# A change to a kernel

A Trainium2 kernel in raw Bass. Each change is traced through the code before it is run; then its result is given, and at the end why.

## The inputs

From the reference program:

~~~python
D_MODEL = 1024
BATCH = 1
SEQ = 2048
DEPTH = 1
CTX_LEN = 256
GRID_W = 64
D_MIX = D_MODEL
D_MLSTM = D_MIX // 2
D_HYENA = D_MIX - D_MLSTM
MLSTM_HEADS = 4
MLSTM_HEAD_DIM = D_MLSTM // MLSTM_HEADS
MLSTM_CHUNK = 64
N_GATES = 4 * MLSTM_HEADS
SHORT_CONV = 3
HYENA_ORDER = 2
FILTER_BANDS = 8
FILTER_EMB = 1 + 2 * FILTER_BANDS
FILTER_HIDDEN = 64
DECAY_TARGET = 1e-2
FAST_DECAY_PCT = 0.3
SLOW_DECAY_PCT = 1.5
MIN_DECAY = math.log(DECAY_TARGET) / SLOW_DECAY_PCT
MAX_DECAY = math.log(DECAY_TARGET) / FAST_DECAY_PCT
RMS_EPS = 1e-6
SPLIT_SIZES = [2 * D_MLSTM, D_MLSTM, D_MLSTM, D_MLSTM, N_GATES, (HYENA_ORDER + 1) * D_HYENA, D_HYENA]
D_IN = sum(SPLIT_SIZES)
kernel_name = "hybrid_mlstm_hyena_prefix_dit"
~~~

The reference program's inputs, by name, type and shape:

~~~text
x: float32 [1, 2048, 1024]
c: float32 [1, 1024]
ctx: float32 [1, 256, 1024]
c_ctx: float32 [1024]
w_mod: float32 [1, 1024, 3072]
b_mod: float32 [1, 3072]
pre_gain: float32 [1, 1024]
post_gain: float32 [1, 1024]
w_in: float32 [1, 1024, 4624]
b_gates: float32 [1, 16]
conv_qk_w: float32 [1, 3, 1024]
conv_qk_b: float32 [1, 1024]
mh_gain: float32 [1, 512]
hy_conv_w: float32 [1, 3, 1536]
hy_conv_b: float32 [1, 1536]
filt_w1: float32 [1, 17, 64]
filt_b1: float32 [1, 64]
filt_freq: float32 [1, 2, 64]
filt_w2: float32 [1, 64, 64]
filt_b2: float32 [1, 64]
filt_w3: float32 [1, 64, 1024]
filt_bias: float32 [1, 2, 512]
w_out: float32 [1, 1024, 1024]
~~~

## The kernel

This version passes the check below. Parts that the changes do not touch are left out, as marked.

~~~python
from collections import namedtuple
from contextlib import ExitStack
import math
import numpy as np
import concourse.bass as bass
from concourse import mybir
from concourse.alu_op_type import AluOpType as ALU
ACT = mybir.ActivationFunctionType
AX = mybir.AxisListType
F32 = mybir.dt.float32
F32R = mybir.dt.float32r
P = 128
D = 1024
KD = D // P
T_LAT, T_CTX = 2048, 256
T_ALL = T_CTX + T_LAT
NT_CTX, NT_LAT = T_CTX // P, T_LAT // P
NT = NT_CTX + NT_LAT
# ... lines 19 to 21 left out
CH = 512
EPS = 1e-6
SLOT = 256
N_SLOTS = 18
TILE = 512
HID = 64
HALF_T = T_LAT // 2
MAGIC = 12582912.0
TWO_PI_A = 6.28125
# ... lines 31 to 40 stand in the diff
    sb = lambda name, shape, dt=F32: ctx.enter_context(nc.sbuf_tensor(name, shape, dt))
    ps = lambda name, shape, dt=F32: ctx.enter_context(nc.psum_tensor(name, shape, dt))
    return sb, ps
def spread(src):
    return src.partition_broadcast(P)
def wait_count(engine, sem, g, per, const):
    if not isinstance(g, int):
        engine.wait_ge(sem, g * per + const)
    elif per * g + const > 0:
        engine.wait_ge(sem, per * g + const)
# ... lines 51 to 53 left out
EDGE = 2
# ... lines 55 to 57 left out
K_TILES, V_TILES, B_TILES, A_TILES = 20, NT + EDGE, 16, NT_LAT + EDGE
# ... lines 59 to 77 left out
class Opening:
    def __init__(self, nc, ctx, base):
        sem = sem_maker(nc, ctx)
        at = lambda name, shape, offset, dt=F32: nc.alloc_sbuf_tensor_at(name, shape, dt, offset=base + offset)
# ... lines 82 to 87 left out
        self.xin = at("xin", [P, T_LAT], X_AT)
        self.group_in = sem("group_in")
        self.bias_in = sem("bias_in_h")
        self.x_in = sem("x_in")
# ... lines 92 to 100 left out
    def load_x(self, sp, s, block_row):
        sp.dma_start(self.xin[:, :], s["hy"][block_row]).then_inc(self.x_in, 16)
def project(nc, d, s, svec, ident, hidden, opening):
    with ExitStack() as ctx:
        sb, ps = mem_makers(nc, ctx)
        sem = sem_maker(nc, ctx)
        stage = sb("stage", [P, 3, KD, SLOT])
        w_hi = sb("w_hi", [P, 2, KD, SLOT], F32R)
        w_lo = sb("w_lo", [P, 2, KD, SLOT], F32R)
        with nc.sbuf_tensor("mods", [P, N_MOD - 3, KD, SLOT], F32) as mods:
# ... lines 111 to 132 left out
        whole = work[:, 0:2 * TILE]
# ... lines 134 to 151 left out
        rows = [work[:, 0:D], work[:, D:2 * D]] + \
            [stage[:, 2, :, :].rearrange("p k n -> p (k n)")[:, i * D:(i + 1) * D] for i in range(2)]
        bank = [ps(f"bank{i}", [P, TILE]) for i in range(8)]
# ... lines 155 to 179 left out
        bank_free = sem("bank_free")
# ... lines 181 to 215 left out
        def _(sp):
            def load_x(j):
                src = d["ctx"][j * P:(j + 1) * P, :] if j < NT_CTX else d["x"][(j - NT_CTX) * P:(j - NT_CTX + 1) * P, :]
                sp.dma_start(rows[row_of(j)], src).then_inc(x_loaded[row_of(j)], 16)
# ... lines 220 to 229 left out
            for par in range(2):
                sp.wait_ge(mod_used, par + 1)
                sp.dma_start(stage[:, par, :, :], d["w_in"][par]).then_inc(w_loaded[par], 16)
# ... lines 233 to 238 left out
            def load_after(item, par):
                sp.wait_ge(w_hi_ready, item + 1)
                sp.wait_ge(w_lo_ready, item + 1)
                sp.dma_start(stage[:, par, :, :], d["w_in"][item + 1]).then_inc(w_loaded[par], 16)
            sp.wait_ge(w_hi_ready, 1)
            sp.wait_ge(w_lo_ready, 1)
            sp.dma_start(stage[:, 0, :, 0:P], d["w_gate"]).then_inc(w_loaded[0], 16)
# ... lines 246 to 254 left out
            def load_gate(c):
                if c:
                    sp.wait_ge(gate_step, KD * c)
                else:
                    sp.wait_ge(xt_ready, NT)
                sp.dma_start(stage_g, d["w_mod"][N_MOD + c]).then_inc(gate_in, 16)
            def row_transfers(n):
# ... lines 262 to 297 left out
                if n == ROWS_OUT:
                    sp.wait_ge(dve_row, 13)
                    sp.wait_ge(act_row, 6)
                    for dr in range(2):
                        sp.dma_start(s["rows"][dr], mrow[:, dr, :]).then_inc(rows_out, 16)
# ... lines 303 to 358 left out
            for m in range(B_TILES):
# ... lines 360 to 366 left out
                if m == 8:
                    for slot in range(4):
                        sp.wait_ge(stored[slot], 16 * len(range(slot, O0, 4)))
                    sp.wait_ge(tile_ready, Z0 + B_TILES // 2)
# ... lines 371 to 376 left out
        def _(pe):
            def turn(j):
# ... lines 379 to 465 left out
            with pe.Fori(0, 4) as g:
                for half in range(2):
                    weights(2 * g + (5 + half))
                    for m in range(8):
                        b, j = divmod(m, 4)
                        m += 8 * half
                        pe.wait_ge(bank_free, B_TILES * g + (Q0 + m - 3))
                        channels_tile((Q0 + m) % 4, (5 + half) % 2, b * P, *LAT_T[j])
            def hidden_sums(layer):
                for j in range(2):
                    cut = slice(j * TILE, (j + 1) * TILE)
                    w, src = (fw2[:, :], hidden[:, cut]) if layer else (fw1[:, :], feats[:, cut])
                    pe.matmul(bank[4 + j][:, :], w, src, start=True, stop=True).then_inc(hid_sum, 1)
# ... lines 479 to 500 left out
        def _(act):
# ... lines 502 to 518 left out
            def high(j):
                act.wait_ge(ht_act, j + 1)
                act.wait_ge(ht_dve, j + 1)
                act.copy(h_hi[:, :, bass.ts(j, P)], ht[j % 2]).then_inc(hi_ready, 1)
            def split(item, par, loads, done_tiles, width=SLOT):
# ... lines 524 to 526 left out
                act.copy(w_hi[:, par, :, 0:width], stage[:, par, :, 0:width]).then_inc(w_hi_ready, 1)
            def begin(n, slot, turn):
                act.wait_ge(tile_ready, n + 1)
                if not (isinstance(turn, int) and turn == 0):
                    act.wait_ge(stored[slot], 16 * turn)
# ... lines 532 to 535 left out
            def conv_begin(n, slot, turn, c, r, width, blk):
# ... lines 537 to 539 left out
                act.copy(raw[r][:, 0:width], bank[slot][:, 0:width]).then_inc(raw_ready, 1)
# ... lines 541 to 550 left out
            def take_mod(row):
# ... lines 552 to 554 left out
                act.copy(modrow[row % 2], bank[row][0:2, :]).then_inc(mod_rows, 1)
# ... lines 556 to 610 left out
            for i, (t, c0, width) in enumerate(pair_steps(NT)):
# ... lines 612 to 618 left out
                if n == TAKE_COLS:
                    act.wait_ge(rows_turned, 1)
                    act.wait_ge(gate_sum, 4)
                    act.copy(cols, bank[5][:, 0:6 * HC]).then_inc(cols_ready, 1)
# ... lines 623 to 651 left out
            for m in range(B_TILES):
# ... lines 653 to 656 left out
                if m == 9:
                    act.wait_ge(hid_ready, 4)
                    act.wait_ge(w_lo_ready, 19)
                    for e in range(2):
                        high = slice(e * HALF_P, (e + 1) * HALF_P)
                        act.copy(opening.layer[high, e, :], hidden[high, :]).then_inc(opening.layer_hi, 1)
                    act.wait_ge(opening.group_in, 32)
                    act.copy(opening.w3_hi[:, :], opening.w3[:, :]).then_inc(opening.w3_high, 1)
        @block.gpsimd
        def _(pool):
# ... lines 667 to 692 left out
        def _(dve):
# ... lines 694 to 755 left out
            for n in range(K_TILES + 1):
# ... lines 757 to 760 left out
                if n:
                    m, _, width = k_tile(n - 1)
# ... lines 763 to 895 left out
class Early:
    def __init__(self, nc, ctx, base):
        sem = sem_maker(nc, ctx)
        at = lambda name, shape, offset: nc.alloc_sbuf_tensor_at(name, shape, F32, offset=base + offset)
# ... lines 900 to 926 left out
        for half in range(2):
# ... lines 928 to 934 left out
def mixer(nc, d, s, out, ident, early):
    with ExitStack() as ctx:
        sb, ps = mem_makers(nc, ctx)
# ... lines 938 to 960 left out
        late = nc.alloc_sbuf_tensor_at("late", [P, 6 * D], F32, offset=early.raw_offset)
# ... lines 962 to 999 left out
        x_in = [sem(f"xo_in{i}") for i in range(2)]
# ... lines 1001 to 1045 left out
        def _(sp):
# ... lines 1047 to 1080 left out
            def load_x(n):
                b = n % 2
                if n < 2:
                    sp.wait_ge(wo_low_m, HEADS)
                sp.dma_start(x[:, b], d["x"][bass.ts(lat(n), P), :]).then_inc(x_in[b], 16)
# ... lines 1086 to 1089 left out
            for c in range(SLOTS, NT):
                load_kv(c)
                if c == 5:
                    sp.wait_ge(early.y_out, 16 * GROUPS)
# ... lines 1094 to 1119 left out
        def _(pool):
# ... lines 1121 to 1140 left out
            def scale_q(n, dr):
# ... lines 1142 to 1145 left out
                pool.tensor_tensor(w, w, qT[:, kv_slot(n)], ALU.mult).then_inc(q_scaled, 1)
            def gates(n):
# ... lines 1148 to 1150 left out
                pool.tensor_tensor(og[:, b], h, og[:, b], ALU.mult).then_inc(gated, 1)
                pool.wait_ge(gated, n + 1)
                pool.tensor_tensor(zg[:, b], og[:, b], zg[:, b], ALU.mult).then_inc(zz_ready, 1)
# ... lines 1154 to 1195 left out
        def _(pe):
# ... lines 1197 to 1298 left out
        def _(act):
# ... lines 1300 to 1308 left out
            def take_backward(c):
                slot = {0: NT_LAT - 1, 1: NT_LAT}.get(c, c - 3)
                act.wait_ge(ub_ready, backward_done(c))
                act.copy(CB[:, slot].rearrange("p (a b) v -> p a b v", a=2), psN[:, 1]).then_inc(ub_taken, 1)
# ... lines 1313 to 1315 left out
            def high_wo(k):
                act.wait_ge(early.wo_in, 48)
                if k < HEADS:
                    if k == 0:
                        act.wait_ge(early.y_out, 16 * GROUPS)
# ... lines 1321 to 1323 left out
                else:
                    act.copy(w_hi[:, k, :], raw[:, k, :]).then_inc(wo_high, 1)
# ... lines 1326 to 1360 left out
            def high_hyena(n):
# ... lines 1362 to 1364 left out
                act.copy(y_hi[:, HEADS:KD, :], yh[:, n % 2]).then_inc(yh_hi, 1)
            def high_mlstm(n):
# ... lines 1367 to 1369 left out
                act.copy(y_hi[:, 0:HEADS, :], psY[:, :, :]).then_inc(ym_hi, 1)
# ... lines 1371 to 1404 left out
        def _(dve):
# ... lines 1406 to 1427 left out
            def low_wo(k):
                dve.wait_ge(wo_high, k + 1)
                dve.scalar_tensor_tensor(w_lo[:, k, :], raw[:, k, :], gains[:, k:k + 1],
                                         w_hi[:, k, :].bitcast(F32), ALU.mult, ALU.subtract).then_inc(wo_low_m, 1)
# ... lines 1432 to 1451 left out
            def heads_out(n):
# ... lines 1453 to 1460 left out
                dve.scalar_tensor_tensor(dn, size, -1.0, floor, ALU.mult, ALU.max).then_inc(den_step, 1)
# ... lines 1462 to 1466 left out
                dve.tensor_tensor(h.rearrange("p (a b) v -> p a b v", a=2), psN[:, 0, :, :, 0:DH],
                                  dn[:, 0].unsqueeze(3).to_broadcast([P, 2, 2, DH]), ALU.mult).then_inc(h_step, 1)
# ... lines 1469 to 1499 left out
            def gate_out(n):
# ... lines 1501 to 1505 left out
                for c in range(2):
                    cut = slice(c * TILE, (c + 1) * TILE)
                    dve.wait_ge(squared, 2 * n + c + 1)
                    dve.tensor_tensor(z[:, b, cut], acc[:, c, :], gate[:, cut], ALU.mult).then_inc(z_ready, 1)
            def residual(n):
# ... lines 1511 to 1513 left out
                dve.wait_ge(x_in[b], 16 * (n // 2) + 16)
# ... lines 1515 to 1532 left out
                    gate_out(n - 2)
                if n >= 2:
                    residual(n - 2)
GROUPS = CH // P
# ... lines 1537 to 1542 stand in the diff
BANKS = 8
def inner_pairs(u, norm):
    tiles = []
    for t in range(Q_TILES):
        tiles += [(u, "inverse", t)] if u != "P" else []
        tiles += [(u, "f_inner", t)]
        tiles += [(u, "norm", norm)] if norm is not None and t == NORM_AFTER else []
# ... lines 1550 to 1560 stand in the diff
def filter_rows_tiles(u):
# ... lines 1562 to 1569 stand in the diff
        tiles += inner_and_outer(o) + filter_rows_tiles(o)
        tiles += in_time_tiles(o) if ahead and o == 0 else []
        tiles += inner_pairs(o, 0 if ahead else None)
# ... lines 1573 to 1588 stand in the diff
    if stage in ("in_time", "x_inner", "back"):
        return "dve"
    if stage in ("x_outer", "turn", "x_rows", "f_inner") and t % 2:
        return "dve"
    return "act"
Place = namedtuple("Place", "nth bank taken_by count before")
OPENING = opening_tiles()
GROUP = unit_tiles(0, True) + unit_tiles(1, True)
TAIL = unit_tiles(0, False) + unit_tiles(1, False)
# ... lines 1598 to 1600 left out
def placed(tiles, start, earlier):
    places, free, counts = {}, dict(earlier), {"act": 0, "dve": 0}
    for i, tile in enumerate(tiles):
        e, bank = taker(tile), (start + i) % BANKS
# ... lines 1605 to 1608 left out
IN_OPENING, LEFT = placed(OPENING, -FILLED_FIRST, {})
IN_GROUP, LEFT_BY_GROUP = placed(GROUP, 0, LEFT)
IN_TAIL, _ = placed(TAIL, 0, LEFT)
assert LEFT == LEFT_BY_GROUP
def hyena(nc, d, s, ident, hidden, opening, early):
    with ExitStack() as ctx:
        sb, ps = mem_makers(nc, ctx)
        sem = sem_maker(nc, ctx)
        layer, w3, w3_hi, w3_lo = opening.layer, opening.w3, opening.w3_hi, opening.w3_lo
        fb, window, xin = opening.fb, opening.window, opening.xin
        sb("layer_h", [P, LAYER_BYTES // 4])
        ones = sb("ones_h", [P, P])
# ... lines 1621 to 1630 stand in the diff
        Bf = sb("Bf", [P, NQ, 8, N2])
        A2f = sb("A2f", [P, NQ, P])
        assert nc.sbuf_base == early.raw_offset + HANDED_BYTES - X_AT
        x2 = sb("x2", [P, T_LAT])
        tables = sb("tables", [P, 2, NQ, P])
        H = sb("H", [P, 2, NQ, P])
        spectrum = sb("spectrum", [P, NQ, P])
        zh = sb("zh", [P, T_LAT])
        nat = sb("nat", [P, N2, P])
# ... lines 1640 to 1653 stand in the diff
        const_in = sem("const_in_h")
        const_set = sem("const_set_h")
        group_in, x_in = opening.group_in, opening.x_in
        gates_in = sem("gates_in")
        spread_in = [sem(f"spread_in{t}") for t in range(Q_TILES)]
        layer_lo, w3_high, w3_low = opening.layer_lo, opening.w3_high, opening.w3_low
        square_part = sem("square_part")
        summed = sem("tile_summed")
        taken = {"act": sem("taken_act"), "dve": sem("taken_dve")}
# ... lines 1663 to 1667 left out
        f_ready = sem("f_ready")
# ... lines 1669 to 1672 left out
            return tile[0] == "P" or isinstance(g, int) and g == 0
# ... lines 1674 to 1677 left out
        def wait_filled(engine, g, tile):
            if in_opening(g, tile):
                engine.wait_ge(summed, IN_OPENING[tile].nth)
            else:
                wait_count(engine, summed, g, len(GROUP), FILLED_FIRST + place(g, tile).nth)
            return place(g, tile).bank
        def wait_taken(engine, g, tile, groups_ago=0):
            at = IN_GROUP[tile] if groups_ago else place(g, tile)
            e = at.taken_by
            if in_opening(g, tile):
                engine.wait_ge(taken[e], at.count)
            else:
                wait_count(engine, taken[e], g, TAKEN[e], FIRST[e] + at.count - groups_ago * TAKEN[e])
        def wait_all_taken(engine, g, u, stage, tiles):
            for t in (tiles - 2, tiles - 1):
                wait_taken(engine, g, (u, stage, t))
        def wait_bank(g, tile):
            at = place(g, tile)
            if at.before:
                e, n = at.before
                if in_opening(g, tile):
                    nc.tensor.wait_ge(taken[e], n)
                else:
                    wait_count(nc.tensor, taken[e], g, TAKEN[e], FIRST[e] + n)
            return at.bank
        @block.sync
        def _(sp):
# ... lines 1705 to 1711 stand in the diff
            sp.wait_ge(w3_low, 1)
# ... lines 1713 to 1720 stand in the diff
                    for part in range(2):
                        src = spectrum[part * HALF_P:(part + 1) * HALF_P, 4 * t:4 * t + 4, :]
# ... lines 1723 to 1733 stand in the diff
                        opening.load_third(sp, d, g + 1)
# ... lines 1735 to 1742 stand in the diff
                wait_taken(sp, g, (1, "back", F_TILES - 1))
                sp.dma_start(s["y"][:, :, g, :].rearrange("c p t -> p c t"),
                             x2[:, :].rearrange("p (c t) -> p c t", t=P)).then_inc(y_out, 16)
                if ahead:
# ... lines 1747 to 1749 left out
            with sp.Fori(1, GROUPS - 1) as g:
# ... lines 1751 to 1753 left out
        def _(pool):
# ... lines 1755 to 1761 left out
            def body(g):
                add_crossed(g, 0)
                wait_count(pool, gates_in, g, 32, 32)
                pool.tensor_tensor(x2[:, :], x2[:, :], zh[:, :], ALU.mult).then_inc(gated, 1)
# ... lines 1766 to 1769 left out
            body(GROUPS - 1)
        @block.tensor
        def _(pe):
            def outer_tile(g, tile, src, t):
                dst = by_k1[wait_bank(g, tile)]
                for i in range(2):
# ... lines 1776 to 1787 stand in the diff
                    mm = pe.transpose(dst[:, i, :], src[:, 4 * t + i, :, :].rearrange("p a n -> p (a n)"), ident[:, :])
                mm.then_inc(summed, 1)
            def in_time(g, u):
                for t in range(W_TILES):
                    dst = bank[wait_bank(g, (u, "in_time", t))]
# ... lines 1793 to 1797 left out
                    mm.then_inc(summed, 1)
            def norm(g, u, order, unit):
                wait_count(pe, n2_summed, g, 2, unit)
                pe.matmul(bank[wait_bank(g, (u, "norm", order))][:, 0:P], ones[:, :], sums[:, :],
                          start=True, stop=True).then_inc(summed, 1)
            def filter_rows(g, u):
                wait_all_taken(pe, g, u, "f_outer", S_TILES)
                for t in range(Q_TILES):
                    to_rows(g, (u, "f_rows", t), Bf, t)
            def inner_tile(g, u, stage, rows, src, t):
                wait_taken(pe, g, (u, rows, t))
                dst = by_four[wait_bank(g, (u, stage, t))]
                for i in range(4):
                    mm = pe.matmul(dst[:, i, :], tables[:, 0, 4 * t + i, :], src[:, 4 * t + i, :], start=True, stop=True)
                mm.then_inc(summed, 1)
            def inverse(g, o, t):
                wait_count(pe, added, g, 2 * Q_TILES, o * Q_TILES + t + 1)
                dst = by_four[wait_bank(g, (o, "inverse", t))]
                for i in range(4):
# ... lines 1817 to 1835 stand in the diff
                    to_rows(g, (o, "x_rows", t), B, t)
            pe.wait_ge(layer_lo, 2)
# ... lines 1838 to 1844 stand in the diff
                if n % 4 == 0:
                    pe.wait_ge(square_part, n // 4 + 1)
# ... lines 1847 to 1853 stand in the diff
            norm(0, "P", 1, 1)
            filter_rows(0, "P")
            pe.wait_ge(filter_in, 16)
# ... lines 1857 to 1879 stand in the diff
                        in_time(g, o)
                    for t in range(Q_TILES):
                        inverse(g, o, t)
                        inner_tile(g, o, "f_inner", "f_rows", A2f, t)
                        if ahead and t == NORM_AFTER:
                            norm(g, o, 0, o + 2)
                else:
                    for t in range(Q_TILES):
                        inner_tile(g, o, "x_inner", "x_rows", A2, t)
# ... lines 1889 to 1917 stand in the diff
            body(0, True)
            with pe.Fori(1, GROUPS - 1) as g:
                body(g, True)
            body(GROUPS - 1, False)
        def outer_view(dst, t):
# ... lines 1923 to 1933 stand in the diff
                wait_count(act, group_in, g, 32, 32 * loads)
                act.copy(w3_hi[:, :], w3[:, :]).then_inc(w3_high, 1)
            def square(g, u, order, buffer):
                wait_taken(act, g, ("P" if u == "P" else 0, "in_time", W_TILES - 1))
                act.activation(buffer, f[:, order], ACT.Square).then_inc(squared, 1)
            def root(g, u, order):
                src = bank[wait_filled(act, g, (u, "norm", order))]
                act.activation(total[:, :], src[:, 0:P], ACT.Sqrt, bias=guard[:, 0:1]).then_inc(taken["act"], 1)
            def take_turned(g, u, dst):
                for t in range(0, F_TILES, 2):
                    take(g, (u, "turn", t), dst[:, 4 * t:4 * t + 4])
            def take_signal_rows(g, o):
                for t in range(0, Q_TILES, 2):
                    take(g, (o, "x_rows", t), A2[:, 4 * t:4 * t + 4])
# ... lines 1948 to 1956 left out
                for t in (2 * i, 2 * i + 1):
                    wait_taken(act, 0, ("P", "in_time", t))
                cut = slice(4 * i, 4 * i + 4)
                act.activation(in_Bf[:, cut], f[:, 0, cut], ACT.Square).then_inc(square_part, 1)
# ... lines 1961 to 1988 stand in the diff
                if ahead:
                    square(g, o, o, in_Bf)
                for t in range(Q_TILES):
                    take_inverse(g, o, t)
                    if more:
# ... lines 1994 to 2002 stand in the diff
            body(0, True)
            with act.Fori(1, GROUPS - 1) as g:
                body(g, True)
            body(GROUPS - 1, False)
        @block.vector
        def _(dve):
            def take(g, tile, dst):
                src = by_four[wait_filled(dve, g, tile)]
                dve.tensor_copy(dst, src).then_inc(taken["dve"], 1)
            def take_outer(g, u, stage, dst, tiles=range(1, S_TILES, 2)):
                for t in tiles:
                    src = by_k1[wait_filled(dve, g, (u, stage, t))]
                    dve.tensor_copy(outer_view(dst, t), src).then_inc(taken["dve"], 1)
            def take_turned(g, u, dst):
                for t in range(1, F_TILES, 2):
                    take(g, (u, "turn", t), dst[:, 4 * t:4 * t + 4])
            def take_signal_rows(g, o):
                for t in range(1, Q_TILES, 2):
                    take(g, (o, "x_rows", t), A2[:, 4 * t:4 * t + 4])
# ... lines 2022 to 2024 left out
            def weigh(g, u, loads):
                wait_count(dve, group_in, g, 32, 32 * loads)
                for t in range(W_TILES):
                    src = by_order[wait_filled(dve, g, (u, "in_time", t))]
                    at = slice(2 * t, 2 * t + 2)
                    dve.tensor_tensor(f[:, :, at, :].rearrange("p o n c -> p n o c"), src,
                                      window[:, at, :].unsqueeze(2).to_broadcast([P, 2, 2, P]),
                                      ALU.mult).then_inc(taken["dve"], 1)
# ... lines 2033 to 2039 left out
            def scale(g, order, unit):
# ... lines 2041 to 2047 left out
                wait_count(dve, opening.bias_in, g, 16, 16 if unit < 2 else 32)
                row = f[P // 2:P // 2 + 1, order, 0, :]
                dve.tensor_tensor(row, row, fb[P // 2:P // 2 + 1, order, :], ALU.add).then_inc(f_ready, 1)
# ... lines 2051 to 2055 left out
            take_outer(0, 0, "x_outer", B, (1,))
            scale(0, 0, 0)
            take_outer(0, 0, "x_outer", B, (3, 5, 7))
            sum_squares(0, 1, in_A2f)
            invert(0, "P", 1)
            scale(0, 1, 1)
# ... lines 2062 to 2068 stand in the diff
                if t >= 2:
                    wait_count(dve, added, g, 2 * Q_TILES, o * Q_TILES + t - 1)
                src, at = by_four[wait_filled(dve, g, (o, "x_inner", t))], slice(4 * t, 4 * t + 4)
                re, im = slice(0, HALF_P), slice(HALF_P, P)
                dve.tensor_tensor(prod[:, at, :], src, H[:, 0, at, :], ALU.mult)
                dve.tensor_tensor(crossed[im, t % 2], src[re], H[re, 1, at, :], ALU.mult)
                dve.scalar_tensor_tensor(crossed[re, t % 2], src[im], -1.0, H[im, 1, at, :], ALU.mult, ALU.mult)\
# ... lines 2076 to 2086 stand in the diff
                    if o == 0:
                        if not (isinstance(g, int) and g == 0):
                            low_w3(g, 2)
                        weigh(g, 0, 2)
                    sum_squares(g, o + 2, in_Bf)
                if more:
                    take_spectrum(g, o, 1)
                    take_spectrum(g, o, 3)
                if ahead:
                    invert(g, o, 0)
                if more:
                    take_spectrum(g, o, 5)
                if ahead:
                    scale(g, o, o + 2)
# ... lines 2101 to 2116 stand in the diff
            body(0, True)
            with dve.Fori(1, GROUPS - 1) as g:
                body(g, True)
            body(GROUPS - 1, False)
def build(nc, d, out, stages=("project", "hyena", "output")):
# ... lines 2122 to 2129 left out
    with ExitStack() as ctx:
        svec = ctx.enter_context(nc.sbuf_tensor("svec", [P, KD, 2], F32))
        ident = ctx.enter_context(nc.sbuf_tensor("ident", [P, P], F32))
        with nc.sbuf_tensor("hidden", [P, HALF_T], F32) as hidden:
            handed = nc.sbuf_base
            opening, early = Opening(nc, ctx, handed), Early(nc, ctx, handed)
            project(nc, d, s, svec, ident, hidden, opening)
            if "hyena" in stages:
                hyena(nc, d, s, ident, hidden, opening, early)
        if "output" in stages:
            mixer(nc, d, s, out, ident, early)
# ... lines 2141 to 2167 stand in the diff
    f = np.float32
    pos = np.arange(T_LAT, dtype=f)
    bands = np.arange(1, 9, dtype=f)
    ang = f(2.0 * math.pi / T_LAT) * pos[:, None] * bands[None, :]
    feats = np.concatenate([(pos / f(T_LAT))[:, None], np.sin(ang), np.cos(ang)], -1).astype(f)
# ... lines 2173 to 2184 left out
def lay_out(a):
# ... lines 2186 to 2188 left out
    qk, v, o, zm, g, hy, zh = np.split(w, cuts[:-1], axis=1)
# ... lines 2190 to 2194 left out
    for kind in range(4):
        at = slice(32 * kind, 32 * kind + HEADS)
# ... lines 2197 to 2204 left out
    outer, tables, back = dft_tables()
    feats, window = filter_tables()
    row = np.arange(P)
    before = row[:, None] <= row[None, :]
# ... lines 2209 to 2238 left out
~~~

## The check

Each version is built for the chip and then run in the instruction-level simulator with its race detector on. The run must end, and the outputs must be finite and agree with the reference within bounds. A version can fail by a data race, a semaphore race, a deadlock, NaN or inf, wrong values, a read of memory that it has not written, or a refusal by the build. The simulator fills memory that was never written with NaN and refuses most reads of bytes that still belong to an earlier tile.

## Change 1, to the kernel above

~~~diff
--- before.py
+++ after.py
@@ -31,10 +31,11 @@
 TWO_PI_B = 2 * math.pi - TWO_PI_A
 PI_DOWN = 3.1415925
 N2 = 16
-N1 = 192
-N = N1 * N2
-K1 = N1 // 2
-NQ = K1 // 4
+FOLD = 4
+LONG = N2 * FOLD
+N1 = 48
+N = N1 * LONG
+NQ = N1 // 2
 def sem_maker(nc, ctx):
     return lambda name: ctx.enter_context(nc.semaphore(name))
 def mem_makers(nc, ctx):
@@ -1537,6 +1538,7 @@
 S_TILES = N2 // 2
 Q_TILES = NQ // 4
 F_TILES = N2 // 4
+B_TILES = NQ // 4
 W_TILES = N2 // 2
 HALF_P = P // 2
 NORM_AFTER = 4
@@ -1550,11 +1552,14 @@
     return tiles
 def filter_outer_tiles(u):
     return [(u, "f_outer", t) for t in range(S_TILES)]
+def early_outer(o):
+    return range(0, 0 if o else 3)
 def inner_and_outer(o):
-    tiles = []
+    tiles, late = [], range(len(early_outer(o)), S_TILES)
+    slots = Q_TILES - 1
     for t in range(Q_TILES):
         tiles += [(o, "x_inner", t)]
-        tiles += filter_outer_tiles(o)[S_TILES * t // (Q_TILES - 1):S_TILES * (t + 1) // (Q_TILES - 1)]
+        tiles += [(o, "f_outer", late[k]) for k in range(len(late) * t // slots, min(len(late) * (t + 1) // slots, len(late)))]
     return tiles
 def in_time_tiles(u):
     return [(u, "in_time", t) for t in range(W_TILES)]
@@ -1562,8 +1567,18 @@
     return [(u, "f_rows", t) for t in range(Q_TILES)]
 def signal_tiles(o, stage):
     return [(o, stage, t) for t in range({"x_outer": S_TILES, "turn": F_TILES, "x_rows": Q_TILES}[stage])]
+def back_tiles(o):
+    rows, back = [(o, "back_rows", t) for t in range(B_TILES)], [(o, "back", t) for t in range(F_TILES)]
+    return rows[0:3] + back[0:1] + rows[3:4] + back[1:2] + rows[4:6] + back[2:4]
+def back_turn_outer():
+    tiles = back_tiles(0)
+    turn, outer = signal_tiles(0, "turn"), signal_tiles(1, "x_outer")
+    return (tiles[:-1] + turn[0:1] + tiles[-1:] + turn[1:2] + outer[0:2] + turn[2:3] + outer[2:4] + turn[3:4]
+            + outer[4:8])
 def unit_head(o, more):
-    return signal_tiles(o, "x_outer") + (signal_tiles(o, "turn") if more else []) + signal_tiles(o, "x_rows")
+    if o == 0:
+        return signal_tiles(0, "x_outer") + [(0, "f_outer", t) for t in early_outer(0)] + signal_tiles(0, "x_rows")
+    return (signal_tiles(1, "turn") if more else []) + signal_tiles(1, "x_rows")
 def unit_body(o, ahead):
     more, tiles = ahead or o == 0, []
     if more:
@@ -1573,16 +1588,13 @@
     else:
         tiles += [(o, "x_inner", t) for t in range(Q_TILES)]
         tiles += [(o, "inverse", t) for t in range(Q_TILES)]
-    for t in range(F_TILES + 1):
-        tiles += [(o, "back_rows", 2 * t + r) for r in range(2)] if t < F_TILES else []
-        tiles += [(o, "back", t - 1)] if t else []
-    return tiles
+    return tiles + (back_tiles(1) if o else back_turn_outer())
 def unit_tiles(o, ahead):
     return unit_head(o, ahead or o == 0) + unit_body(o, ahead)
 def opening_tiles():
     tiles = in_time_tiles("P") + signal_tiles("P", "turn") + [("P", "norm", 0)] + signal_tiles(0, "x_outer")
     tiles += filter_outer_tiles("P") + [("P", "norm", 1)] + filter_rows_tiles("P") + inner_pairs("P", None)
-    tiles += signal_tiles(0, "x_rows") + signal_tiles(0, "turn")
+    tiles += signal_tiles(0, "x_rows") + [(0, "f_outer", t) for t in early_outer(0)]
     return tiles + unit_body(0, True) + unit_tiles(1, True)
 def taker(tile):
     _, stage, t = tile
@@ -1621,10 +1633,10 @@
         guard = sb("guard_h", [P, 1])
         sums = sb("sums", [P, P])
         total = sb("total", [P, P])
-        outer = sb("outer", [P, 2 * K1])
-        back = sb("back", [K1, 2, P])
-        sb("rest_h", [P, 184])
-        x1 = sb("x1", [P, N2, P])
+        outer = sb("outer", [P, 2 * FOLD * NQ])
+        back = sb("back", [P, 3, P])
+        sb("rest_h", [P, 56])
+        x1 = sb("x1", [P, T_LAT])
         assert nc.sbuf_base == early.raw_offset
         sb("x_h", [P, T_LAT])
         f = sb("f", [P, 2, N2, P])
@@ -1640,14 +1652,15 @@
         B = sb("B", [P, NQ, 8, N2])
         Bi = B[:, :, :, :].rearrange("p q a n -> p (q a n)").rearrange("p (m q j) -> p m q j", q=NQ, j=4)
         A2 = sb("A2", [P, NQ, P])
-        Ai = sb("Ai", [K1, 2, N2, P])
+        Bi_rows = B[:, :, :, :].rearrange("p q a n -> p (q a n)").rearrange("p (b k) -> p b k", k=P)
+        Ai = sb("Ai", [P, NQ, P])
         prod = sb("prod", [P, NQ, P])
         crossed = hidden[:, :].rearrange("p (b q c) -> p b q c", b=2, q=4)
         in_Bf = Bf[:, :, :, :].rearrange("p q a n -> p (q a n)")[:, 0:N2 * P].rearrange("p (n c) -> p n c", n=N2)
         in_A2f = A2f[:, 0:N2, :]
         bank = [ps(f"bank_h{i}", [P, TILE]) for i in range(BANKS)]
         by_four = [b[:, :].rearrange("p (b n) -> p b n", b=4) for b in bank]
-        by_k1 = [b[:, 0:4 * K1].rearrange("p (b a q) -> p b a q", b=2, a=8) for b in bank]
+        by_k1 = [b[:, 0:2 * 8 * NQ].rearrange("p (b a q) -> p b a q", b=2, a=8) for b in bank]
         by_order = [b[:, :].rearrange("p (n o c) -> p n o c", n=2, o=2) for b in bank]
         start_in = sem("start_in")
         filter_in = sem("filter_in")
@@ -1705,7 +1718,7 @@
             def load_gates(g):
                 sp.dma_start(x2[:, :], s["hy"][g + 2 * GROUPS]).then_inc(gates_in, 16)
                 sp.dma_start(zh[:, :], s["zh"][g]).then_inc(gates_in, 16)
-            sp.dma_start(outer[:, :], d["outer"].rearrange("p a k -> p (a k)")).then_inc(start_in, 16)
+            sp.dma_start(outer[:, :], d["outer"]).then_inc(start_in, 16)
             sp.dma_start(tables[:, 0, :, :], d["tables"][:, 0]).then_inc(filter_in, 16)
             for dst, src in ((tables[:, 1, :, :], d["tables"][:, 1]), (back[:, :, :], d["back"])):
                 sp.dma_start(dst, src).then_inc(const_in, 16)
@@ -1713,8 +1726,8 @@
             for t in (W_TILES - 2, W_TILES - 1):
                 wait_taken(sp, 0, ("P", "in_time", t))
             opening.load_third(sp, d, 1)
-            wait_filled(sp, 0, ("P", "turn", F_TILES - 1))
-            opening.load_x(sp, s, GROUPS)
+            def load_gate(g):
+                sp.dma_start(x1[:, :], s["hy"][g + GROUPS]).then_inc(x_in, 16)
             def spread_spectrum(g, u):
                 for t in range(Q_TILES):
                     wait_taken(sp, g, (u, "f_inner", t))
@@ -1723,11 +1736,12 @@
                         for half in range(2):
                             sp.dma_start(H[half * HALF_P:(half + 1) * HALF_P, part, 4 * t:4 * t + 4, :], src)\
                               .then_inc(spread_in[t], 16)
+            load_gate(0)
             spread_spectrum(0, "P")
             load_gates(0)
             def body(g, ahead):
                 if ahead:
-                    wait_filled(sp, g, (0, "turn", F_TILES - 1))
+                    wait_filled(sp, g, (0, "x_rows", 0))
                     opening.load_x(sp, s, g + 1)
                     wait_count(sp, f_ready, g, 2, 2)
                     if not (isinstance(g, int) and g == 0):
@@ -1735,8 +1749,8 @@
                     opening.load_bias(sp, d, g + 1)
                 spread_spectrum(g, 0)
                 if ahead:
-                    wait_filled(sp, g, (1, "turn", F_TILES - 1))
-                    opening.load_x(sp, s, g + (GROUPS + 1))
+                    wait_filled(sp, g, (0, "turn", F_TILES - 1))
+                    load_gate(g + 1)
                     spread_spectrum(g, 1)
                 else:
                     early.load(sp, d, s)
@@ -1776,12 +1790,11 @@
                     mm = pe.matmul(dst[:, i, :, :].rearrange("p a q -> p (a q)"), src[:, 2 * t + i, :], outer[:, :],
                                    start=True, stop=True)
                 mm.then_inc(summed, 1)
-            def turn_x(g, u):
-                for t in range(F_TILES):
-                    dst = by_four[wait_bank(g, (u, "turn", t))]
-                    for i in range(4):
-                        mm = pe.transpose(dst[:, i, :], xin[:, 4 * t + i:T_LAT:N2], ident[:, :])
-                    mm.then_inc(summed, 1)
+            def turn_tile(g, u, src, t):
+                dst = by_four[wait_bank(g, (u, "turn", t))]
+                for i in range(4):
+                    mm = pe.transpose(dst[:, i, :], src[:, 4 * t + i:T_LAT:N2], ident[:, :])
+                mm.then_inc(summed, 1)
             def to_rows(g, tile, src, t):
                 dst = by_four[wait_bank(g, tile)]
                 for i in range(4):
@@ -1817,19 +1830,33 @@
                     q = 4 * t + i
                     mm = pe.matmul(dst[:, i, :], prod[:, q, :], tables[:, 1, q, :], start=True, stop=True)
                 mm.then_inc(summed, 1)
-            def outer_signal(g, o):
-                for t in range(S_TILES):
-                    if t % 2 == 0:
-                        if o:
-                            wait_taken(pe, g, (0, "back", t // 2))
-                        elif isinstance(g, int) and g == 0:
-                            wait_taken(pe, g, ("P", "turn", t // 2))
-                        else:
-                            wait_taken(pe, g, (1, "turn", t // 2), 1)
-                    outer_tile(g, (o, "x_outer", t), nat, t)
-            def turn_next(g, o):
-                wait_count(pe, x_in, g, 32, 32 + 16 * o)
-                turn_x(g, o)
+            def outer_signal(g, o, t):
+                if t % 2 == 0:
+                    if o:
+                        wait_taken(pe, g, (0, "turn", t // 2))
+                    elif isinstance(g, int) and g == 0:
+                        wait_taken(pe, g, ("P", "turn", t // 2))
+                    else:
+                        wait_taken(pe, g, (1, "turn", t // 2), 1)
+                outer_tile(g, (o, "x_outer", t), nat, t)
+            def outer_filter(g, o, t):
+                if t == 0:
+                    wait_count(pe, f_ready, g, 2, o + 2)
+                outer_tile(g, (o, "f_outer", t), f[:, 1 - o], t)
+            def back_rows(g, o, t):
+                dst = by_four[wait_bank(g, (o, "back_rows", t))]
+                for i in range(4):
+                    mm = pe.transpose(dst[:, i, :], Bi_rows[:, 4 * t + i, :], ident[:, :])
+                mm.then_inc(summed, 1)
+            def back_tile(g, o, t):
+                wait_taken(pe, g, (o, "back_rows", (6 * t + 5) // 4))
+                dst = bank[wait_bank(g, (o, "back", t))]
+                for half in range(2):
+                    for b in range(3):
+                        at = 2 * P * half + HALF_P * b
+                        mm = pe.matmul(dst[:, at:at + P], Ai[:, 6 * t + 3 * half + b, :], back[:, b, :],
+                                       start=(half == 0 and b == 0), stop=(half == 1 and b == 2))
+                mm.then_inc(summed, 1)
             def signal_rows(g, o):
                 wait_all_taken(pe, g, o, "x_outer", S_TILES)
                 for t in range(Q_TILES):
@@ -1838,7 +1865,8 @@
             pe.wait_ge(w3_low, 1)
             in_time(0, "P")
             pe.wait_ge(x_in, 16)
-            turn_x(0, "P")
+            for t in range(F_TILES):
+                turn_tile(0, "P", xin, t)
             pe.wait_ge(const_set, 2)
             dst = bank[wait_bank(0, ("P", "norm", 0))][:, 0:P]
             for n in range(N2):
@@ -1847,7 +1875,8 @@
                 mm = pe.matmul(dst, ones[:, :], in_Bf[:, n, :], start=(n == 0), stop=(n == N2 - 1))
             mm.then_inc(summed, 1)
             pe.wait_ge(start_in, 16)
-            outer_signal(0, 0)
+            for t in range(S_TILES):
+                outer_signal(0, 0, t)
             pe.wait_ge(f_ready, 1)
             for t in range(S_TILES):
                 outer_tile(0, ("P", "f_outer", t), f[:, 0], t)
@@ -1857,23 +1886,29 @@
             for t in range(Q_TILES):
                 inner_tile(0, "P", "f_inner", "f_rows", A2f, t)
             signal_rows(0, 0)
-            turn_next(0, 0)
+            for t in early_outer(0):
+                outer_filter(0, 0, t)
             pe.wait_ge(const_in, 32)
             def unit(g, o, ahead):
                 more = ahead or o == 0
-                if not (isinstance(g, int) and g == 0 and o == 0):
-                    outer_signal(g, o)
+                if o:
                     if more:
-                        turn_next(g, o)
-                    signal_rows(g, o)
+                        wait_count(pe, x_in, g, 32, 48)
+                        for t in range(F_TILES):
+                            turn_tile(g, 1, xin, t)
+                    signal_rows(g, 1)
+                elif not (isinstance(g, int) and g == 0):
+                    for t in range(S_TILES):
+                        outer_signal(g, 0, t)
+                    for t in early_outer(0):
+                        outer_filter(g, 0, t)
+                    signal_rows(g, 0)
                 if more:
                     for _, stage, t in inner_and_outer(o):
                         if stage == "x_inner":
                             inner_tile(g, o, "x_inner", "x_rows", A2, t)
                         else:
-                            if t == 0:
-                                wait_count(pe, f_ready, g, 2, o + 2)
-                            outer_tile(g, (o, "f_outer", t), f[:, 1 - o], t)
+                            outer_filter(g, o, t)
                     filter_rows(g, o)
                     if ahead and o == 0:
                         wait_count(pe, w3_low, g, 1, 2)
@@ -1889,29 +1924,16 @@
                     for t in range(Q_TILES):
                         inverse(g, o, t)
                 wait_taken(pe, g, (o, "inverse", Q_TILES - 1))
-                for t in range(F_TILES + 1):
-                    if t < F_TILES:
-                        for r in range(2):
-                            dst = by_four[wait_bank(g, (o, "back_rows", 2 * t + r))]
-                            for i in range(4):
-                                mm = pe.transpose(dst[0:K1, i, :], Bi[:, N2 * r + 4 * t + i, :, :].rearrange("c q j -> c (q j)"),
-                                                  ident[:, :])
-                            mm.then_inc(summed, 1)
-                    if t:
-                        n2 = 4 * (t - 1)
-                        wait_taken(pe, g, (o, "back_rows", 2 * t - 1))
-                        dst = by_four[wait_bank(g, (o, "back", t - 1))]
-                        if o == 0:
-                            for r in range(2):
-                                mm = pe.matmul(dst[:, :, :], back[:, r, :],
-                                               Ai[:, r, n2:n2 + 4, :].rearrange("k n c -> k (n c)"),
-                                               start=(r == 0), stop=(r == 1))
-                        else:
-                            for i in range(4):
-                                for r in range(2):
-                                    mm = pe.matmul(dst[:, i, :], Ai[:, r, n2 + i, :], back[:, r, :],
-                                                   start=(r == 0), stop=(r == 1))
-                        mm.then_inc(summed, 1)
+                for u, stage, t in back_tiles(1) if o else back_turn_outer():
+                    if stage == "back_rows":
+                        back_rows(g, o, t)
+                    elif stage == "back":
+                        back_tile(g, o, t)
+                    elif stage == "turn":
+                        wait_taken(pe, g, (0, "back", t))
+                        turn_tile(g, 0, x1, t)
+                    else:
+                        outer_signal(g, 1, t)
             def body(g, ahead):
                 unit(g, 0, ahead)
                 unit(g, 1, ahead)
@@ -1923,11 +1945,11 @@
             return dst[:, :, :, 2 * t:2 * t + 2].rearrange("p q a n -> p n a q")
         @block.scalar
         def _(act):
-            def take(g, tile, dst, rows=P):
+            def take(g, tile, dst):
                 src = by_four[wait_filled(act, g, tile)]
-                act.copy(dst, src[0:rows]).then_inc(taken["act"], 1)
-            def take_outer(g, u, stage, dst, step):
-                for t in range(0, S_TILES, step):
+                act.copy(dst, src).then_inc(taken["act"], 1)
+            def take_outer(g, u, stage, dst, tiles):
+                for t in tiles:
                     src = by_k1[wait_filled(act, g, (u, stage, t))]
                     act.copy(outer_view(dst, t), src).then_inc(taken["act"], 1)
             def high_w3(g, loads):
@@ -1961,28 +1983,31 @@
             take_turned(0, "P", nat)
             root(0, "P", 0)
             square(0, "P", 1, in_A2f)
-            take_outer(0, 0, "x_outer", B, 2)
-            take_outer(0, "P", "f_outer", Bf, 1)
+            take_outer(0, 0, "x_outer", B, range(0, S_TILES, 2))
+            take_outer(0, "P", "f_outer", Bf, range(S_TILES))
             root(0, "P", 1)
             take_filter_rows(0, "P")
             for t in range(Q_TILES):
                 take_spectrum(0, "P", t)
             take_signal_rows(0, 0)
+            take_outer(0, 0, "f_outer", Bf, early_outer(0))
             high_w3(0, 2)
-            take_turned(0, 0, x1)
             def take_inverse(g, o, t):
                 src = by_four[wait_filled(act, g, (o, "inverse", t))]
                 act.copy(Bi[:, :, 4 * t:4 * t + 4, :],
                          src.rearrange("p q (m j) -> p m q j", j=4)).then_inc(taken["act"], 1)
             def unit(g, o, ahead):
                 more = ahead or o == 0
-                if not (isinstance(g, int) and g == 0 and o == 0):
-                    take_outer(g, o, "x_outer", B, 2)
+                if o:
                     if more:
-                        take_turned(g, o, nat if o else x1)
-                    take_signal_rows(g, o)
+                        take_turned(g, 1, nat)
+                    take_signal_rows(g, 1)
+                elif not (isinstance(g, int) and g == 0):
+                    take_outer(g, 0, "x_outer", B, range(0, S_TILES, 2))
+                    take_outer(g, 0, "f_outer", Bf, early_outer(0))
+                    take_signal_rows(g, 0)
                 if more:
-                    take_outer(g, o, "f_outer", Bf, 1)
+                    take_outer(g, o, "f_outer", Bf, range(len(early_outer(o)), S_TILES))
                     if ahead and o == 0 and not (isinstance(g, int) and g == 0):
                         high_w3(g, 2)
                     take_filter_rows(g, o)
@@ -1994,9 +2019,16 @@
                         take_spectrum(g, o, t)
                     if ahead and t == NORM_AFTER:
                         root(g, o, 0)
-                for t in range(F_TILES):
-                    for r in range(2):
-                        take(g, (o, "back_rows", 2 * t + r), Ai[:, r, 4 * t:4 * t + 4, :], K1)
+                for tile in back_tiles(1) if o else back_turn_outer():
+                    _, stage, t = tile
+                    if taker(tile) != "act":
+                        continue
+                    if stage == "back_rows":
+                        take(g, tile, Ai[:, 4 * t:4 * t + 4, :])
+                    elif stage == "turn":
+                        take(g, tile, nat[:, 4 * t:4 * t + 4])
+                    else:
+                        take_outer(g, 1, "x_outer", B, (t,))
             def body(g, ahead):
                 unit(g, 0, ahead)
                 unit(g, 1, ahead)
@@ -2062,7 +2094,6 @@
             for t in range(1, Q_TILES, 2):
                 take_spectrum(0, "P", t)
             take_signal_rows(0, 0)
-            take_turned(0, 0, x1)
             low_w3(0, 2)
             def products(g, o, t):
                 wait_count(dve, spread_in[t], g, 2 * 64, 64 * (o + 1))
@@ -2076,11 +2107,13 @@
                    .then_inc(taken["dve"], 1)
             def unit(g, o, ahead):
                 more = ahead or o == 0
-                if not (isinstance(g, int) and g == 0 and o == 0):
-                    take_outer(g, o, "x_outer", B)
+                if o:
                     if more:
-                        take_turned(g, o, nat if o else x1)
-                    take_signal_rows(g, o)
+                        take_turned(g, 1, nat)
+                    take_signal_rows(g, 1)
+                elif not (isinstance(g, int) and g == 0):
+                    take_outer(g, 0, "x_outer", B)
+                    take_signal_rows(g, 0)
                 for t in range(Q_TILES):
                     products(g, o, t)
                 if ahead:
@@ -2101,16 +2134,19 @@
                 if o:
                     wait_count(dve, gated, g, 1, 1)
                 else:
-                    for t in (F_TILES - 2, F_TILES - 1):
-                        wait_taken(dve, g, (0, "turn", t))
-                for t in range(F_TILES):
-                    tile = by_four[wait_filled(dve, g, (o, "back", t))]
-                    if o:
-                        y = x2[:, :].rearrange("p (t n) -> p n t", n=N2)[:, 4 * t:4 * t + 4, :]
-                        ins = dve.tensor_tensor(y, tile, y, ALU.mult)
+                    wait_count(dve, x_in, g, 32, 48 if ahead else 32)
+                for tile in back_tiles(1) if o else back_turn_outer():
+                    _, stage, t = tile
+                    if taker(tile) != "dve":
+                        continue
+                    if stage == "back":
+                        src = bank[wait_filled(dve, g, tile)][:, :].rearrange("p (n b m) -> p m b n", n=4, b=FOLD)
+                        y = (x2 if o else x1)[:, :].rearrange("p (m b n) -> p m b n", b=FOLD, n=N2)[:, :, :, 4 * t:4 * t + 4]
+                        dve.tensor_tensor(y, src, y, ALU.mult).then_inc(taken["dve"], 1)
+                    elif stage == "turn":
+                        take(g, tile, nat[:, 4 * t:4 * t + 4])
                     else:
-                        ins = dve.tensor_tensor(nat[:, 4 * t:4 * t + 4, :], tile, x1[:, 4 * t:4 * t + 4, :], ALU.mult)
-                    ins.then_inc(taken["dve"], 1)
+                        take_outer(g, 1, "x_outer", B, (t,))
             def body(g, ahead):
                 unit(g, 0, ahead)
                 unit(g, 1, ahead)
@@ -2141,27 +2177,33 @@
 def columns(v):
     return np.ascontiguousarray(v.reshape(-1, P).T)
 def dft_tables():
-    n1, k1 = np.arange(P), np.arange(K1)
-    n2, k2 = np.arange(N2), np.arange(N2)
+    n1, k1 = np.arange(P // FOLD), np.arange(NQ)
+    n2, k2 = np.arange(LONG), np.arange(LONG)
     ang = -2 * np.pi * np.outer(n1, k1 + 0.5) / N1
-    outer = np.stack([np.cos(ang), np.sin(ang)], 1)
-    fwd = np.zeros((NQ, 4, 2, N2, 4, 2, N2))
-    inv = np.zeros((NQ, 4, 2, N2, 4, 2, N2))
+    outer = np.zeros((P // FOLD, FOLD, 2, FOLD, NQ))
+    for b in range(FOLD):
+        outer[:, b, 0, b], outer[:, b, 1, b] = np.cos(ang), np.sin(ang)
+    outer = outer.reshape(P, 2 * FOLD * NQ)
+    fwd = np.zeros((NQ, 2, LONG, 2, LONG))
+    inv = np.zeros((NQ, 2, LONG, 2, LONG))
     for q in range(NQ):
-        for j in range(4):
-            a = -2 * np.pi * (n2[:, None] * (NQ * j + q + 0.5) / N + n2[:, None] * k2 / N2)
-            c, z = np.cos(a), np.sin(a)
-            fwd[q, j, 0, :, j, 0, :], fwd[q, j, 1, :, j, 0, :] = c, -z
-            fwd[q, j, 0, :, j, 1, :], fwd[q, j, 1, :, j, 1, :] = z, c
-            c, z = c.T, -z.T
-            inv[q, j, 0, :, j, 0, :], inv[q, j, 1, :, j, 0, :] = c, -z
-            inv[q, j, 0, :, j, 1, :], inv[q, j, 1, :, j, 1, :] = z, c
-    fwd = fwd.transpose(0, 2, 1, 3, 5, 4, 6).reshape(NQ, P, P)
-    inv = inv.transpose(0, 2, 1, 3, 5, 6, 4).reshape(NQ, P, P)
+        a = -2 * np.pi * (n2[:, None] * (q + 0.5) / N + n2[:, None] * k2 / LONG)
+        c, z = np.cos(a), np.sin(a)
+        fwd[q, 0, :, 0, :], fwd[q, 1, :, 0, :] = c, -z
+        fwd[q, 0, :, 1, :], fwd[q, 1, :, 1, :] = z, c
+        c, z = c.T, -z.T
+        inv[q, 0, :, 0, :], inv[q, 1, :, 0, :] = c, -z
+        inv[q, 0, :, 1, :], inv[q, 1, :, 1, :] = z, c
+    fwd = fwd.reshape(NQ, P, P)
+    inv = inv.reshape(NQ, P, 2, FOLD, N2).transpose(0, 1, 4, 3, 2).reshape(NQ, P, P)
+    tables = np.stack([fwd, inv], 0).transpose(2, 0, 1, 3)
     ang = 2 * np.pi * np.outer(k1 + 0.5, n1 + N1 // 3) / N1
-    back = np.stack([np.cos(ang), -np.sin(ang)], 1) * (2.0 / N)
-    back = back.reshape(4, NQ, 2, P).transpose(1, 0, 2, 3).reshape(K1, 2, P)
-    tables = np.stack([fwd, inv], 0).transpose(2, 0, 1, 3)
+    whole = np.zeros((4, NQ, 2, 2, 4, 2, P // FOLD))
+    for pair in range(4):
+        for i in range(2):
+            whole[pair, :, i, 0, pair, i], whole[pair, :, i, 1, pair, i] = np.cos(ang), -np.sin(ang)
+    whole = whole.reshape(3, P, 2 * P) * (2.0 / N)
+    back = np.stack([whole[b, :, HALF_P * b:HALF_P * b + P] for b in range(3)], 1)
     f = lambda a: np.ascontiguousarray(a.astype(np.float32))
     return f(outer), f(tables), f(back)
 def filter_tables():
~~~

### Trace

**Step 1. Hunks in order.**
- Constants: FOLD=4, LONG=64, N1=48, N=48*64=3072 (unchanged), NQ=24 (unchanged). K1 is gone.
- Module level beside `S_TILES`: new `B_TILES = NQ // 4` = 6.
- Tile lists: `early_outer`, `inner_and_outer`, `back_tiles`, `back_turn_outer`, the unit heads and the opening.
- SBUF: `outer`, `back`, `rest_h`, `x1`, `Ai`, `Bi_rows`. PSUM view: `by_k1`.
- SP: the x1 gate load is now a DMA on `x_in`, and the waits before `load_x` change.
- PE: `turn_tile`, `outer_signal`, `outer_filter`, `back_rows`, `back_tile`, and the unit order.
- ACT and DVE: takes follow the new lists; DVE multiplies back tiles in place into x1 or x2.
- Host: new DFT tables.

**Step 2. Space.** `outer` has 2*4*24=192 floats, as before (2*96). `back` grows from 256 to 384 floats, and `rest_h` falls from 184 to 56. The change is +128-128=0, and `x1` stays at 2048, so `assert nc.sbuf_base == early.raw_offset` still holds. `Ai` falls from 4096 floats to 3072. `by_k1` covers 384 columns, inside one bank of 512.

**Step 3. Early f_outer.** Does the early filter read f too soon? PE runs `wait_count(pe, f_ready, g, 2, o + 2)` at t=0.
- For g=0, o=0 the value is 2, met by `scale(0, 0, 0)` and `scale(0, 1, 1)`.
- For g=1 it is 4, met by the two scales of group 0.
- The source is `f[:, 1]`, which the second scale finishes.
- The tile list puts tiles 0..2 after x_outer, and PE and ACT use the same order in both the opening and the group. In the opening the list is x_rows then f_outer, and ACT takes them in that order.

The remaining five tiles use slots 5: t=0..4 give one each and t=5 gives `min(6,5)`, so none. All eight appear.

**Step 4. back tiles.** `back_tile` t waits for back_rows (6t+5)//4: t=0 gives 1, t=1 gives 2, t=2 gives 4, t=3 gives 5. The list puts rows 0..2 before back 0, row 3 before back 1, and rows 4 and 5 before backs 2 and 3. Each needed row precedes its reader, and ACT takes rows in order. Output columns are 256*half+64*b plus 128, at most 256+128+128=512, within the bank. On a chip the overlapping windows accumulate: only the first matmul has start, so new columns overwrite on clear bits and overlaps add. The Trainium skill's page "PSUM — Partial Sum Buffer" states this per-column behaviour for trn2. The bands match `whole[b, :, 64b:64b+128]`.

**Step 5. x1 and x_in.** In the opening, x_in reaches 16 (xin), then `load_gate(0)` makes 32, then `load_x(g+1)` makes 48. DVE waits 48 when ahead, and PE's later turn also waits 48. The gate DMA for g+1 waits for `(0, "turn", 3)` filled, so PE has read x1. The next xin load waits for filled x_rows 0 of the group, after the previous turn from xin in PE order. PE turn t waits for back t taken, whose columns are 4t..4t+3 modulo 16, exactly those that turn t reads.

**Step 6. The name B_TILES.** Is it new? The file already has `K_TILES, V_TILES, B_TILES, A_TILES = 20, NT + EDGE, 16, NT_LAT + EDGE` at module level. The added assignment is at module level too, later in the file. `project` runs only when `build` is called, after both assignments, so every `B_TILES` in its body reads 6. No printed line of `project` rebinds it. Constants computed at import before line 1538 keep 16.

**Step 7. Effect in the PE loop.** The printed loop is `with pe.Fori(0, 4) as g`, with two halves of eight tiles, so 16 tiles per trip into banks `(Q0 + m) % 4`. Its guard is `pe.wait_ge(bank_free, B_TILES * g + (Q0 + m - 3))`.
- g=0: Q0+m-3 is right; the tile four back must be free.
- g=1, m=0: this is tile Q0+16. Its bank last held tile Q0+12, so the wait must be Q0+13. It is now 6+Q0-3 = Q0+3, already met when tile Q0+6 was started.
- g=1, m=15: Q0+18 instead of Q0+28.
- g=3, m=0: Q0+15 instead of Q0+45.

PE can therefore write a bank while its taker is reading it. The same-bank, same-quadrant access is unordered. Does `weights(...)` close this? It waits on weight splits, and neither the printed load nor the split copy depends on bank tile Q0+12 being taken. ACT `split` has left-out waits, including a `done_tiles` parameter; those concern tiles that PE has done with the weight buffer, judging by the name only. Even a wait at the start of a half would not order the last four tiles of that half.

**Step 8. The other uses.** SP's `for m in range(B_TILES)` never reaches `if m == 8`, and ACT's never reaches `if m == 9`. That ACT block holds the printed copies incrementing `opening.layer_hi` and `opening.w3_high`. Later PE has `pe.wait_ge(layer_lo, 2)` and `pe.wait_ge(w3_low, 1)`; their low-part producers are left out but would need the high part. The last project tiles would also go unconsumed, 6 of 16. A hang follows if the run gets that far. The bodies of the Fori loops on the taking engines are left out; if they also used this name in their wait counts, these would step by 6 a trip against PE's 16 tiles, still reading banks PE is refilling.

**Step 9. Weighing.** No fault was found in the hyena rewrite at the places followed. The rebinding of `B_TILES` breaks `project`, which runs first. The weak `bank_free` wait from the second Fori trip comes before the missing m == 8 and m == 9 blocks, which come at the end of that phase. The forecast is a data race on a PSUM bank, with a deadlock as the runner-up.

Verdict before the run: it fails with a data race (chance of passing: 3 in 100).

### Result

The version failed with a data race.

~~~text
PsumBankConflict: PSUM bank conflict (core 0): PE WRITE(bank1) and the earlier Activation READ(bank1) both use PSUM bank 1, partitions 0-31, and nothing orders them: the earlier instruction is Activation instruction #253 and engine PE is only synchronized with Activation instructions through #250.
Prior Instruction I-4363 : ACT Activation out=[dt.float32@work_set+1536:[[3072, 128], [1, 512]]] in=[dt.float32@bank1_set:[[512, 128], [1, 512]], dt.float32@coef_set+31:[[80, 128], [1, 1]], dt.float32@coef_set+29:[[80, 128], [1, 1]], 0] func=ActivationFunctionType.Identity  update:S[bank_free]++1
Current Instruction I-2060 :  PE Matmult wait:S[bank_free]>=R[PE_tmp_2057] out=[dt.float32@bank1_set:[[512, 128], [1, 512]]] in=[dt.float32r@h_hi_set+256:[[18432, 128], [1, 512]], dt.float32r@w_hi_set+2048:[[4096, 128], [1, 128]]] start_tensor_calc=True stop_tensor_calc=False tile_size=(128, 128) tile_position=(0, 0) 
~~~

## Why change 1 failed

Another version passed the same check. Against the failing version:

~~~diff
--- before.py
+++ after.py
@@ -1538,7 +1538,7 @@
 S_TILES = N2 // 2
 Q_TILES = NQ // 4
 F_TILES = N2 // 4
-B_TILES = NQ // 4
+ROW_TILES = NQ // 4
 W_TILES = N2 // 2
 HALF_P = P // 2
 NORM_AFTER = 4
@@ -1568,7 +1568,7 @@
 def signal_tiles(o, stage):
     return [(o, stage, t) for t in range({"x_outer": S_TILES, "turn": F_TILES, "x_rows": Q_TILES}[stage])]
 def back_tiles(o):
-    rows, back = [(o, "back_rows", t) for t in range(B_TILES)], [(o, "back", t) for t in range(F_TILES)]
+    rows, back = [(o, "back_rows", t) for t in range(ROW_TILES)], [(o, "back", t) for t in range(F_TILES)]
     return rows[0:3] + back[0:1] + rows[3:4] + back[1:2] + rows[4:6] + back[2:4]
 def back_turn_outer():
     tiles = back_tiles(0)
@@ -1852,10 +1852,10 @@
                 wait_taken(pe, g, (o, "back_rows", (6 * t + 5) // 4))
                 dst = bank[wait_bank(g, (o, "back", t))]
                 for half in range(2):
-                    for b in range(3):
+                    for b in (0, 2, 1):
                         at = 2 * P * half + HALF_P * b
                         mm = pe.matmul(dst[:, at:at + P], Ai[:, 6 * t + 3 * half + b, :], back[:, b, :],
-                                       start=(half == 0 and b == 0), stop=(half == 1 and b == 2))
+                                       start=(b == 0), stop=(b == 1))
                 mm.then_inc(summed, 1)
             def signal_rows(g, o):
                 wait_all_taken(pe, g, o, "x_outer", S_TILES)
~~~

The new module-level line `B_TILES = NQ // 4` rebinds a name that `project` already uses as 16 (`K_TILES, V_TILES, B_TILES, A_TILES = 20, NT + EDGE, 16, NT_LAT + EDGE`). Python resolves the global when `build` runs, so `project` sees 6.

Each trip of PE's `Fori(0, 4)` still makes 16 tiles, but its guard becomes `6 * g + (Q0 + m - 3)`. At g=0 it is right. At g=1, m=0, tile Q0+16 reuses the bank of tile Q0+12 and needs Q0+13, yet waits only for Q0+3. PE may then write while Activation still reads.

The message fits: a Matmult waits on `bank_free` through a register, against an Activation read of bank1 that itself increments `bank_free`. Offsets `w_hi_set+2048` and `h_hi_set+256` point to half 0, m=0. Trip g=1 is likely, since the trip is not printed.

The rule comes from the code's own tile count and from the message: accesses of two engines to one bank and quadrant must be ordered. In the passing kernel the value 16 supplied the order.

Renaming the new constant to `ROW_TILES`, and its use in `back_tiles`, restores 16. That is a cure. The passing version also changes `back_tile` in `hyena`: its matmul order becomes `(0, 2, 1)`, and `start` and `stop` are now set once per half. Those lines do not touch `project` or `bank_free`, so they cannot remove the reported conflict. No run shown tests the rename alone, so whether the version would pass without them is not settled.

A chip would be harmed too. The Trainium skill's "PSUM — Partial Sum Buffer" says a TensorE write meeting a ScalarE read in one bank and quadrant raises `PSUM_COLLISION`, and colliding reads mostly return wrong data.

The trace in hindsight. Step 6 decided it by finding the second binding, and step 7 turned it into counts; Q0+3 against Q0+13, Q0+18 against Q0+28 and Q0+15 against Q0+45 all recount correctly.

Step 8 is false in "would also go unconsumed, 6 of 16": `range(6)` handles 6 tiles and leaves 10 of 16.

Step 7's remark on `done_tiles` was a guess from a name, and the taking engines' Fori bodies were left out. The result settles that nothing there orders this pair.

Step 8's hang was not run, and its low-part producers are left out. The passing version lacks that fault, because `B_TILES` is 16 again and m reaches 8 and 9. The report lies in `project`, so this run does not test steps 3 to 5.

To carry over. When a change adds a module-level constant to a long file, search the whole file for that name, earlier functions included. A function called later reads the last binding, so recount every wait and loop that uses it.
